# A change to a kernel

A Trainium2 kernel in Tile. Each change is traced through the code before it is run; then its result is given, and at the end why.

## The inputs

From the reference program:

~~~python
D_MODEL = 1024
BATCH = 1
SEQ = 512
DEPTH = 1
PLE_DIM = 256
D_FF = 2816
MLA_HEADS = 8
MLA_NOPE = 64
MLA_ROPE = 32
MLA_QK = MLA_NOPE + MLA_ROPE
MLA_V = 64
MLA_Q_RANK = 256
MLA_KV_RANK = 128
ROPE_THETA = 10000.0
DIFF_HEADS = 4
DIFF_QK = 64
DIFF_V = 2 * DIFF_QK
MIX_WIDTH = MLA_HEADS * MLA_V + DIFF_HEADS * DIFF_V
IN_SIZES = (MLA_Q_RANK, MLA_KV_RANK, MLA_ROPE,
            DIFF_HEADS * 2 * DIFF_QK, DIFF_HEADS * 2 * DIFF_QK, DIFF_HEADS * DIFF_V)
N_IN = sum(IN_SIZES)
IN_OFFSETS = [int(v) for v in np.cumsum(IN_SIZES)[:-1]]
Q_BLOCK = 128
EPS = 1e-6
CHUNK = 64
N_META = 16
HEAD_DIM = 64
ROPE_DIM = HEAD_DIM // 4
ROPE_THETA_2 = 500000.0
SB_HEADS = 8
DSA_HEADS = 8
KV_LATENT = 128
NOPE_DIM = HEAD_DIM - ROPE_DIM
IDX_HEADS = 8
IDX_DIM = 64
TOPK_MAX = 256
N_GROUPS = 4
EXP_PER_GROUP = 8
N_EXPERTS = N_GROUPS * EXP_PER_GROUP
TOP_E = 2
D_EXPERT = 512
EXPERT_BLOCK = 128
NORM_EPS = 1e-6
SB_W = SB_HEADS * HEAD_DIM
DSA_W = DSA_HEADS * HEAD_DIM
def setup_inputs(seed=0):
    out = dict(first_inputs(seed))
    for name, value in second_inputs(seed + 1).items():
        if name != "x":
            out[name + "_2"] = value
    return out
def setup_inputs(seed=0):
    import zlib
    import numpy as np
    out = dict(_drawn_inputs(seed))
    spreads = {}
    factors = {'g_ffn1': 2.9,
     'g_q_lat': 8.0,
     'g_kv_lat': 4.904,
     'g_mla_q': 8.0,
     'g_mla_k': 7.337,
     'g_diff_q': 3.609,
     'g_diff_k': 3.032,
     'g_diff_sub': 3.057,
     'g_ffn2': 3.96,
     'g_ple_in': 6.951,
     'b_ple_gate': 6.067,
     'g_ple_out': 3.373,
     'norm_mix_g_2': 3.454,
     'b_group_2': 48.168,
     'b_router_2': 41.064,
     'norm_final_g_2': 8.1,
     'norm_ffn_g_2': 8.0}
    for name, (base, spread) in spreads.items():
        noise = np.random.default_rng([zlib.crc32(name.encode()), seed]).standard_normal(out[name].shape)
        drawn = base * np.exp(spread * noise) if base else spread * noise
        out[name] = __import__('jax').numpy.asarray(drawn.astype(out[name].dtype))
    for name, factor in factors.items():
        out[name] = (out[name] * factor).astype(out[name].dtype)
    return out
~~~

## The kernel

This version passes the check below. Parts that the changes do not touch are left out, as marked.

~~~python
import math
import numpy as np
import concourse.bass as bass
import concourse.tile as tile
from concourse import mybir
F32 = mybir.dt.float32
F32R = mybir.dt.float32r
I32 = mybir.dt.int32
AF = mybir.ActivationFunctionType
OP = mybir.AluOpType
AX = mybir.AxisListType
PSUM = bass.MemoryType.PSUM
P = 128
T = 512
D = 1024
KC = D // P
FF = 2816
NFC = FF // P
PARTS = (8, 8, 6)
EPS = 1e-6
# ... lines 21 to 27 stand in the diff
CAP = 64
NE = 32
MARK = -3.0e38
NONE = -2.0e38
HD = 4
LAMBDA_INIT = 0.8 - 0.6 * math.exp(0.0)
def _a(w, cols):
    w = np.take(np.asarray(w), cols, axis=1)
# ... lines 36 to 44 left out
def _col(v):
    return np.ascontiguousarray(np.asarray(v).reshape(-1, P).T)
# ... lines 47 to 50 left out
def layout(inp):
    g = {k: np.asarray(v) for k, v in inp.items()}
    L = {}
    L["xT"] = np.ascontiguousarray(g["x"][0].T.reshape(KC, P, T))
    L["pT"] = np.ascontiguousarray(g["p"][0, 0].T.reshape(2, P, T))
    ar = np.arange
    for n in ("1", "2"):
# ... lines 58 to 63 left out
        for kc in PARTS:
            rows.append(_pad1024(_a(wd[k0 * P : (k0 + kc) * P], ar(D))))
            k0 += kc
# ... lines 67 to 88 left out
    kn = np.concatenate([h * 128 + ar(64) for h in range(HM)])
    L["w_kvup"] = np.ascontiguousarray(np.concatenate([wkv[:, kn], wkv[:, kn + 64]], axis=1)[None])
# ... lines 91 to 113 left out
    ang = np.arange(T, dtype=np.float32)[None, :] * inv[:, None]
# ... lines 115 to 123 left out
def _layout2(g, L):
    ar = np.arange
    p = ar(P)
    L["metaT"] = g["meta_tokens_2"].T.reshape(KC, P, NM).transpose(1, 0, 2).reshape(P, KC * NM)
# ... lines 128 to 140 left out
    L["w_ukv"] = np.concatenate([uk.reshape(P, 512), uv.reshape(P, 512)], axis=1)[None]
# ... lines 142 to 189 left out
class HL:
    def __init__(self, hi, lo):
        self.t = (hi, lo)
    def __getitem__(self, key):
        r, i, c = key
        return self.t[i][r, c]
class Prog:
    def __init__(self, tc, I, O, dbg=None, cap=CAP):
        self.tc, self.nc, self.I, self.O, self.dbg = tc, tc.nc, I, O, dbg or {}
# ... lines 199 to 211 left out
            tc.tile_pool(name="ps", bufs=NS, space=PSUM) as self.ps,
# ... lines 213 to 232 left out
    def U(self, name, w=512, dt=F32):
        return (self.ub if name in SHORT else self.ua).tile([P, w], dt, name=name, tag="u")
    def HL(self, name, w=512):
        return HL(self.U(name + "h", w, F32R), self.U(name + "l", w, F32R))
# ... lines 237 to 241 left out
        return self.ps.tile([P, 512], F32, name="pss", tag="s")
    def PT(self):
        return self.pt.tile([P, 512], F32, name="pst", tag="t")
    def setup(self):
        nc, I, base = self.nc, self.I, self.base
        self.g1 = base.tile([P, 82], F32, name="g1")
        nc.sync.dma_start(self.g1, I["g1"])
        self.h = [base.tile([P, T], F32, name=f"h{m}") for m in range(KC)]
# ... lines 250 to 257 left out
    def setup2(self):
        nc, I, base = self.nc, self.I, self.base
# ... lines 260 to 271 left out
        nc.vector.tensor_reduce(acc, sq.rearrange("p (k m) -> p m k", m=NM), axis=AX.X, op=OP.add)
# ... lines 273 to 275 left out
        ps = self.PT()
        nc.tensor.matmul(ps[:NM, 0:1], acc, self.ones, start=True, stop=True)
        v = self.S("mv", 1)
        nc.vector.tensor_scalar(v[:NM], ps[:NM, 0:1], 1.0 / D, EPS, op0=OP.mult, op1=OP.add)
# ... lines 280 to 283 left out
        nc.scalar.copy(self.rbm, ps[:, 16:32])
# ... lines 285 to 294 left out
    def split(self, hl, src, scale=None, rows=slice(0, P), cols=slice(None), lo=None):
        nc = self.nc
        hi, low = hl[rows, 0, cols], hl[rows, 1, cols]
        if scale is None:
            nc.scalar.activation(hi, src, AF.Copy)
            (lo or nc.vector).tensor_sub(low, src, hi.bitcast(F32))
        else:
            nc.scalar.activation(hi, src, AF.Identity, scale=scale)
            nc.vector.scalar_tensor_tensor(low, src, scale, hi.bitcast(F32), op0=OP.mult, op1=OP.subtract)
    def mm3(self, ps, whi, wlo, xhi, xlo, first, last):
        mm = self.nc.tensor.matmul
        mm(ps, whi, xhi, start=first, stop=False)
        mm(ps, whi, xlo, start=False, stop=False)
        mm(ps, wlo, xhi, start=False, stop=last)
    def gemm(self, ps, w, xs, kc, o=0, stride=P, cols=slice(None)):
        a = slice(None)
        for k in range(kc):
            c = slice(o + k * stride, o + k * stride + P)
            self.mm3(ps, w[:, 0, c], w[:, 1, c], xs[k][a, 0, cols], xs[k][a, 1, cols], k == 0, k == kc - 1)
# ... lines 314 to 321 left out
    def rstd(self, acc, n, name):
        nc = self.nc
        ps = self.PT()
# ... lines 325 to 327 left out
        nc.vector.tensor_scalar(v, ps[:, :4], 1.0 / n, EPS, op0=OP.mult, op1=OP.add)
# ... lines 329 to 332 left out
        ps = self.PT()
# ... lines 334 to 336 left out
    def bc2(self, r, w, o):
        nc = self.nc
        e = self.U("bce")
        nc.vector.tensor_copy(e.rearrange("p (i a b) -> p i a b", i=4, a=2),
                              r.rearrange("p (i w) -> p i w", i=4)[:, :, o : o + 2].unsqueeze(3).to_broadcast([P, 4, 2, 64]))
        ps = self.PT()
# ... lines 343 to 345 left out
    def bcast(self, r, name):
        rb = self.U(f"rb_{name}")
        self.nc.scalar.copy(rb, self.bc1(r))
        return rb
    def row_rstd(self, items):
        nc = self.nc
        w = 2 * len(items)
        ps = self.PT()
# ... lines 354 to 361 left out
        nc.vector.tensor_scalar(v, ps[:, : 4 * w], EPS, None, op0=OP.add)
# ... lines 363 to 365 left out
    def norm_prep(self, m, gcol, xs, acc, meta=False):
        nc = self.nc
        o = NM if meta else 0
        hl = self.HL(f"xs{m}", T + o)
        self.split(hl, self.h[m], scale=self.g1[:, gcol + m : gcol + m + 1], cols=slice(o, T + o))
# ... lines 371 to 376 left out
    def ffn(self, n, xs, rb_of, after):
        nc, I = self.nc, self.I
# ... lines 379 to 381 left out
        for part, kc in enumerate(PARTS):
            hid = []
            for _ in range(kc):
# ... lines 385 to 397 left out
                hl = self.HL(f"hid{c}")
                self.split(hl, t2)
                hid.append(hl)
                c += 1
            for m in range(KC):
                w = self.wload(I[f"w_d{n}"][wd], kc * P)
                wd += 1
                py = self.PT()
                self.gemm(py, w, hid, kc)
                nc.vector.scalar_tensor_tensor(self.h[m], py, 0.5, self.h[m], op0=OP.mult, op1=OP.add)
                if part == len(PARTS) - 1 and after is not None:
                    after(m)
    def transposes(self, dst, src, n=4):
        ps = self.PT()
        for i in range(n):
            self.nc.tensor.transpose(ps[:, i * P : (i + 1) * P], src[:, i * P : (i + 1) * P], self.ident)
        self.nc.scalar.copy(dst, ps)
    def block1(self):
        nc, I = self.nc, self.I
        mm = nc.tensor.matmul
# ... lines 418 to 453 left out
        Y_, q_, k_, vd, L_, M_, oT = {}, {}, {}, {}, {}, {}, [None] * 8
# ... lines 455 to 466 left out
        def mark(key, lag=0.0):
            done[key] = self.clock + lag
# ... lines 469 to 545 left out
        def t_wo(w, half, m2, after=None):
# ... lines 547 to 556 left out
        def need(key):
            while key not in done or self.clock < done[key]:
                yield None
        def diff_n(h):
            yield from need(("qk", h))
            r = L_["qk", h]
            for y, o, g, d, n in ((Y_[h][0], 0, gd[:, h : h + 1], q_, "dq"), (Y_[h][1], 2, self.g1[:, GDK : GDK + 1], k_, "dk")):
                t = self.U("dn")
                nc.vector.scalar_tensor_tensor(t, y, g, self.bc2(r, 4, o), op0=OP.mult, op1=OP.mult)
                d[h] = self.HL(n)
                self.split(d[h], t, lo=nc.gpsimd)
                yield 0.4
            del Y_[h]
        def diff_s(h):
# ... lines 571 to 573 left out
            for i in range(4):
                sm, es = [], []
                for e in range(2):
                    ps = self.PS()
                    tk = slice(i * P, (i + 1) * P)
                    r = slice(64 * e, 64 * e + 64)
                    self.mm3(ps, q[r, 0, tk], q[r, 1, tk], k[r, 0, :], k[r, 1, :], True, True)
                    sb = self.U("sb")
                    mn = self.S("mn", 1)
                    nc.vector.tensor_tensor_reduce(out=sb, in0=ps, in1=dist[i], op0=OP.add, op1=OP.min, scale=1.0,
# ... lines 584 to 586 left out
                    nc.scalar.activation(sb, sb, AF.Exp, bias=mn, scale=-(4.0 ** -(h + 1)), accum_out=s)
                    sm.append(s)
                    es.append(sb)
# ... lines 590 to 594 left out
                ai = self.U("ad")
                nc.vector.scalar_tensor_tensor(ai, es[1], cf, es[0], op0=OP.mult, op1=OP.add)
                a.append(ai)
            M_[h] = (a, r1)
        def diff_o(h):
            yield from need(("v", h))
            a, r1 = M_.pop(h)
            po = self.G()
            for j in range(4):
                at = self.U("at")
                self.cols(at, a, j)
                mm(po, vd[h][:, j * P : (j + 1) * P], at, start=j == 0, stop=j == 3)
                yield 1.3
            y = self.U("yo")
            nc.scalar.copy(y, po)
# ... lines 610 to 612 left out
            for i in range(4):
                mm(st[:, i : i + 1], sq[:, i * P : (i + 1) * P], self.cb1[:, 8:9], start=True, stop=True)
# ... lines 615 to 617 left out
            nc.vector.tensor_scalar(m2, m2, EPS, None, op0=OP.add)
# ... lines 619 to 622 left out
        def diff_f(h):
            y, rr = M_.pop(("f", h))
            t = self.U("on")
            nc.vector.scalar_tensor_tensor(t, y, gs[:, 3:4], self.bc1(rr), op0=OP.mult, op1=OP.mult)
            oT[4 + h] = self.HL(f"oT{4 + h}")
            self.split(oT[4 + h], t)
            yield 0.4
        def mla_kr(_):
            yield from need("kr")
# ... lines 632 to 636 left out
            mm(pk, self.cb1[:, 10:138], t, start=True, stop=True)
            krs = self.U("krs")
            nc.scalar.copy(krs, pk)
            L_["kt"] = [[self.HL("kt") for b in range(2)] for e in range(2)]
            for e in range(2):
                r = slice(64 * (1 - e), 64 * (1 - e) + 64)
                for b in range(2):
                    self.split(L_["kt"][e][b], krs[r], rows=r, lo=nc.gpsimd)
            yield 0.8
        def mla_n(p):
            yield from need(("m", p))
            ys, r = Y_.pop(("m", p)), L_["m", p]
            kn = self.U("kn")
            nc.vector.scalar_tensor_tensor(kn, ys[2], self.g1[:, GMKN : GMKN + 1], self.bc2(r, 6, 4), op0=OP.mult, op1=OP.mult)
            yield 0.4
            q_["m", p], k_["m", p] = [], []
            for e in range(2):
                rn, rr = slice(64 * e, 64 * e + 64), slice(64 * (1 - e), 64 * (1 - e) + 64)
                k = L_["kt"][e][p % 2]
                self.split(k, kn[rn], rows=rn, lo=nc.gpsimd)
                t = self.U("mqn")
                nc.vector.scalar_tensor_tensor(t, ys[e], gs[:, e : e + 1], self.bc2(r, 6, 2 * e), op0=OP.mult, op1=OP.mult)
                nc.vector.tensor_tensor(t[rr], t[rr], rtab[rr], op=OP.mult)
                q = self.HL("mq")
                self.split(q, t, lo=nc.gpsimd)
# ... lines 662 to 664 left out
        def mla_s(p):
            sm = self.S("smm", 8)
            aa = []
            for e in range(2):
                q, k = q_["m", p][e], k_["m", p][e]
                a = []
                for i in range(4):
                    ps = self.PS()
                    tk = slice(i * P, (i + 1) * P)
                    self.mm3(ps, q[:, 0, tk], q[:, 1, tk], k[:, 0, :], k[:, 1, :], True, True)
                    mn = self.S("mn", 1)
                    nc.vector.tensor_reduce(mn, ps, axis=AX.X, op=OP.max, negate=True)
                    ai = self.U("am")
                    nc.scalar.activation(ai, ps, AF.Exp, bias=mn, accum_out=sm[:, 2 * i + e : 2 * i + e + 1])
                    a.append(ai)
                    yield 0.65
                aa.append(a)
            r1 = self.S("r1m", 8)
            nc.vector.reciprocal(r1, sm)
            M_["m", p] = (aa, r1)
        def mla_o(p):
            aa, r1 = M_.pop(("m", p))
            po = self.G()
            vm = vd["m", p]
            for j in range(4):
                for e in range(2):
                    at = self.U("at")
                    self.cols(at, aa[e], j)
                    mm(po[64 * e : 64 * e + 64], vm[:, j * P + 64 * e : j * P + 64 * e + 64], at, start=j == 0, stop=j == 3)
                    yield 0.9
            rbh = self.U("rbh")
            nc.scalar.copy(rbh, self.bc2(r1, 2, 0))
            t = self.U("yom")
            nc.vector.tensor_tensor(t, po, rbh, op=OP.mult)
            oT[p] = self.HL(f"oT{p}")
            self.split(oT[p], t)
            yield 0.4
        for k in range(2):
            raw = self.U("praw")
            nc.scalar.dma_start(raw, I["pT"][k])
            hl = self.HL("pT")
            self.split(hl, raw)
# ... lines 707 to 714 left out
        tasks = qkv(1) + qkv(0)[2:] + qkv(2)
        tasks += [(wA[12], lambda w: t_ql(w, 0)), (wA[13], lambda w: t_ql(w, 1)), (wA[14], lambda w: t_kv(w, 0))] + rs("q")
        tasks += a3[:1] + rs("kv") + rb_("q") + a3[1:2] + rb_("kv") + [(wA[15], lambda w: t_kr(w, 0))] + a3[2:]
        tasks += [(I["w_kvup"][0], lambda w: t_wkv(w, 0))]
        tasks += mla(0) + mla(1) + [(I["w_pp"][0], lambda w: t_ple(w, 0))] + mla(2) + mla(3) + [(I["w_pp"][1], lambda w: t_ple(w, 1))]
        tasks += [(I["w_out"][1, m2], lambda w, m2=m2: t_wo(w, 1, m2)) for m2 in range(4)]
        def attention():
            yield from diff_n(0)
            yield from diff_n(1)
            for h in range(4):
# ... lines 725 to 727 left out
                yield from self.zip_(*s)
# ... lines 729 to 737 left out
            for p in range(4):
                yield from self.zip_(mla_s(p), diff_o(3) if p == 0 else mla_o(p - 1))
# ... lines 740 to 745 left out
        self.merge(attention(), self.stream(tasks), 100.0, 140.0)
# ... lines 747 to 763 left out
        for m in range(KC):
# ... lines 765 to 773 left out
            nc.vector.tensor_tensor(self.h[m], self.h[m], u, op=OP.add)
            self.norm_prep(m, 58, self.xs, self.acc5, meta=True)
        self.dump("h1", self.h)
    def stream(self, tasks):
        ws = {}
        def load(i):
            while i < len(tasks) and tasks[i][0] is None:
                i += 1
            if i < len(tasks) and i not in ws:
                ws[i] = self.wload(tasks[i][0])
        load(0)
        for i, (ap, f) in enumerate(tasks):
# ... lines 786 to 788 left out
            yield from f(ws.pop(i, None))
    @staticmethod
    def zip_(*gens):
        gens = list(gens)
        while gens:
            for g in list(gens):
                try:
                    yield next(g)
                except StopIteration:
                    gens.remove(g)
# ... lines 799 to 820 left out
    def cols(self, at, a, j):
        ps = self.PT()
        for i in range(4):
            self.nc.tensor.transpose(ps[:, i * P : (i + 1) * P], a[i][:, j * P : (j + 1) * P], self.ident)
        if j % 2:
            self.nc.scalar.copy(at, ps)
        else:
            self.nc.vector.tensor_copy(at, ps)
    def rope2(self, y, cols, out):
        nc = self.nc
        n = cols.stop - cols.start
        for o, e in ((0, n),) if n <= 512 else ((0, n // 2), (n // 2, n)):
# ... lines 833 to 838 left out
            nc.vector.tensor_tensor(out[:, o:e], out[:, o:e], t, op=OP.add)
    def mixer2(self):
        nc, I = self.nc, self.I
        mm = nc.tensor.matmul
# ... lines 843 to 846 left out
        nc.scalar.copy(rbx[:, NM:], self.bc1(self.rstd(self.acc5, D, "mix2")))
# ... lines 848 to 853 left out
        def mark(key, lag=2.0):
            done[key] = self.clock + lag
        def need(key):
            while key not in done or self.clock < done[key]:
                yield None
        def proj(w, keys=False):
            if not keys:
                ps = self.G()
                for k in range(KC):
                    c = slice(k * P, k * P + P)
                    self.mm3(ps, w[:, 0, c], w[:, 1, c], xs[k][:, 0, NM:], xs[k][:, 1, NM:], k == 0, k == KC - 1)
                    if k % 2:
                        yield 1.3
                y = self.U("y2")
# ... lines 868 to 871 left out
            for o in (0, HF):
                ps = self.G()[:, :HF]
                cs = slice(o, o + HF)
                for k in range(KC):
                    c = slice(k * P, k * P + P)
                    self.mm3(ps, w[:, 0, c], w[:, 1, c], xs[k][:, 0, cs], xs[k][:, 1, cs], k == 0, k == KC - 1)
# ... lines 878 to 881 left out
        def t_kk(w, _):
            yield from proj(w, True)
            L_["ykk"] = L_["y"]
            mark("kk", 1.0)
        def t_qi(w, c):
            yield from proj(w)
            L_["yqi", c] = L_["y"]
            mark(("qi", c), 1.0)
        vmn = self.U("vmn")
        zms, ems = self.U("zms"), self.U("ems")
        qa_, kp_, va, yaf = {}, {}, {}, {}
        def t_qa(w, p):
            yield from proj(w)
            qa_[p] = self.HL("qa")
            self.split(qa_[p], L_["y"], scale=0.125)
        def t_ka(w, p):
            yield from proj(w, True)
            y = L_["y"]
            kp_[p] = self.HL("kp")
            self.split(kp_[p], y[:, NM:], lo=nc.gpsimd)
# ... lines 902 to 908 left out
            mark(("ka", p))
        def t_va(w, p):
            yield from proj(w, True)
            y = L_["y"]
            kam2 = L_.pop(("kam", p))
            ps = self.PT()
            self.mm3(ps, kam2[:, :128], kam2[:, 128:], qa_[p][:, 0, :], qa_[p][:, 1, :], True, True)
            r = slice(32 * p, 32 * p + 32)
            nc.scalar.copy(zms[r], ps[r])
            yield 0.65
            va[p] = self.U("va")
            self.transposes(va[p], y[:, NM:])
            ps = self.PT()
            nc.tensor.transpose(ps[:NM, :P], y[:, :NM], self.ident)
            nc.scalar.copy(vmn[:NM, p * P : p * P + P], ps[:NM, :P])
            mark(("va", p))
            yield 0.6
        vh, kh_, qp_ = [], {}, {}
        def t_ckv(w, _):
            yield from proj(w, True)
            L_["ckv"] = self.HL("ckv", TK)
            self.split(L_["ckv"], L_["y"])
        def t_ukv(wu, _):
            ckv = L_.pop("ckv")
            for p in range(4):
                kh = self.HL("kh", TK)
                pc = slice(p * P, p * P + P)
                for o in (0, HF):
                    cs = slice(o, o + HF)
                    ps = self.G()[:, :HF]
                    self.mm3(ps, wu[:, 0, pc], wu[:, 1, pc], ckv[:, 0, cs], ckv[:, 1, cs], True, False)
                    mm(ps, self.cb2[:, 256:384], kk[:, cs], start=False, stop=True)
                    self.split(kh, ps, cols=cs)
                    yield 0.8
                kh_[p] = kh
            for j in range(5):
                cs = slice(NM + j * P, NM + j * P + P) if j < 4 else slice(0, NM)
                n = P if j < 4 else NM
                ps = self.G()[:n]
                self.mm3(ps, ckv[:, 0, cs], ckv[:, 1, cs], wu[:, 0, 512:], wu[:, 1, 512:], True, True)
                t = self.U("vh")
# ... lines 950 to 955 stand in the diff
            q = self.U("yqb2")
            self.rope2(y, slice(NM, TK), q)
            qp_[p] = self.HL("qp")
            self.split(qp_[p], q, scale=-0.125)
            mark(("qb", p))
            yield 0.9
        gt, zs, z = {}, [], [None] * 8
# ... lines 963 to 967 left out
        def t_up(w, b, m2):
            while len((ya, yb)[b]) < 4:
                yield None
            for c in range(2):
# ... lines 972 to 975 left out
                g = gt.pop(m)
                t = self.U("zz")
                nc.vector.scalar_tensor_tensor(t, g, 1.0, ps, op0=OP.add, op1=OP.mult)
# ... lines 979 to 981 left out
                else:
                    nc.vector.tensor_add(z[m], z[m], g)
                    hl = self.HL("z")
                    self.split(hl, z[m])
# ... lines 986 to 988 left out
        ki = self.HL("ki", TK)
# ... lines 990 to 993 left out
        def idx():
            yield from need("kk")
            self.rope2(L_["ykk"], slice(0, TK), kk)
            yield 0.9
            for e in range(2):
                self.split(ki, kk[:64], rows=slice(64 * e, 64 * e + 64))
            ps = self.PT()
            for i in range(4):
# ... lines 1002 to 1014 stand in the diff
                    for e in range(2):
                        h = 2 * c + e
                        r = slice(64 * e, 64 * e + 64)
# ... lines 1018 to 1024 stand in the diff
                            nc.vector.tensor_scalar(mk[i], rl[:, :n], wc, None, op0=OP.mult)
# ... lines 1026 to 1031 stand in the diff
                if "score" in self.dbg:
                    nc.sync.dma_start(self.dbg["score"][i][:, :n], mk[i])
        def topk():
            for i in (3, 2, 1, 0):
                n = NK[i]
                for _ in range(16):
                    m8 = self.S("m8", 8)
                    nc.vector.max(out=m8, in_=mk[i])
# ... lines 1040 to 1042 left out
                nc.vector.memset(mk[i][:64, n - 64 : n], 1.0e30)
        tk_ = topk()
        def rank(n):
            for _ in range(n):
                next(tk_, None)
        cr = self.cr
        mask = self.cb2[:, 0:128]
# ... lines 1050 to 1067 stand in the diff
            for g in GR:
# ... lines 1069 to 1075 stand in the diff
                nc.scalar.activation(t, t, AF.Ln, bias=self.ones)
                nc.vector.scalar_tensor_tensor(t, z[:, :w], 0.0, t, op0=OP.max, op1=OP.add)
                dmask(t, g)
                if w == 512:
                    s = self.HL("spl")
                    hi, lo = s[:, 0, :], s[:, 1, :]
                else:
                    s = self.U("splz", 512, F32R)
# ... lines 1084 to 1086 left out
                for j in g:
                    c = slice(OFF[j], OFF[j] + T - j * P)
                    spl[h, j] = (hi[:, c], lo[:, c])
                yield w * 0.00128
        def sb_b(h):
            p, e = h // 2, h % 2
            for g in ((1, 3), (2,), (0,)):
                w = W[g]
# ... lines 1095 to 1111 stand in the diff
                h = 2 * p + e
                for j in range(4):
                    for s in range(2):
                        mm(em[:, j * P :], cr[:, NB + 112 - 16 * h : NB + 240 - 16 * h], spl[h, j][s],
                           start=e == 0 and j == 0 and s == 0, stop=e == 1 and j == 3 and s == 1)
                yield 1.1
            r = slice(32 * p, 32 * p + 32)
            nc.vector.tensor_tensor(ems[r], em[r], zms[r], op=OP.add)
        def sb_o(p):
            yield from need(("va", p))
            po = self.G()
            for j in range(4):
                for e in range(2):
                    mm(po[64 * e : 64 * e + 64, j * P :], va[p][:, j * P + 64 * e : j * P + 64 * e + 64], aa.pop((2 * p + e, j)),
                       start=j == 0, stop=j == 3)
            yield 2.2
            yaf[p] = self.U("yaf")
            nc.scalar.copy(yaf[p], po)
            for j in range(4):
                for q in range(2):
                    spl.pop((2 * p + q, j))
        def sb_meta():
            t = self.U("spm")
            nc.scalar.activation(t, zms, AF.Abs)
            nc.scalar.activation(t, t, AF.Exp, scale=-1.0)
            nc.scalar.activation(t, t, AF.Ln, bias=self.ones)
            nc.vector.scalar_tensor_tensor(t, zms, 0.0, t, op0=OP.max, op1=OP.add)
            sm_ = self.HL("spmh")
            self.split(sm_, t)
            rep, bm = self.U("rep"), self.U("bm")
            nc.sync.dma_start(rep[:NM, :P], I["c_rep"])
            nc.sync.dma_start(bm, I["c_bm"])
            ps = self.PT()
            mm(ps, rep[:NM, :P], vmn[:NM], start=True, stop=True)
            vm = self.HL("vmh")
            t = self.U("vmt")
            nc.vector.tensor_tensor(t, ps, bm, op=OP.mult)
            self.split(vm, t)
            L_["vm"], L_["spm"] = vm, sm_
            yield 0.9
        def sb_meta2():
            em = self.PT()
            sm_ = L_["spm"]
            for s in range(2):
                mm(em, cr[:, TRM : TRM + P], sm_[:, s, :], start=s == 0, stop=s == 1)
            t = self.U("am")
            nc.vector.tensor_tensor(t, em, ems, op=OP.add)
            nc.scalar.activation(t, t, AF.Exp)
            am = self.HL("amh")
            self.split(am, t)
            L_["am"] = am
            yield 0.5
        def sb_out():
            am, vm = L_.pop("am"), L_.pop("vm")
            for p in range(4):
                pc = slice(p * P, p * P + P)
                ps = self.PT()
                self.mm3(ps, vm[:, 0, pc], vm[:, 1, pc], am[:, 0, :], am[:, 1, :], True, True)
                t = self.U("yat")
                nc.vector.tensor_tensor(t, ps, yaf[p], op=OP.add)
                hl = self.HL("ya")
                self.split(hl, t)
                ya.append(hl)
                yield 0.7
            self.dump("ya", [t[:, 0, :].bitcast(F32) for t in ya])
# ... lines 1177 to 1182 stand in the diff
            for e in range(2):
                r = slice(64 * e, 64 * e + 64)
                al = []
                for i in (3, 2, 1, 0):
                    n = NK[i]
                    tk = slice(i * P, i * P + P)
                    sb = self.U("sbb", TK)
                    mn = None
                    for o, e_ in segs(n):
                        ps = self.PS()[:, : e_ - o]
                        self.mm3(ps, qp[r, 0, tk], qp[r, 1, tk], kh[r, 0, o:e_], kh[r, 1, o:e_], True, True)
                        m2 = self.S("mn", 1)
                        nc.vector.tensor_tensor_reduce(out=sb[:, o:e_], in0=ps, in1=mk[i][:, o:e_], op0=OP.add, op1=OP.min,
                                                       scale=1.0, scalar=3.0e38 if mn is None else mn, accum_out=m2)
                        mn = m2
                    nc.scalar.activation(sb[:, :n], sb[:, :n], AF.Exp, bias=mn, scale=-1.0,
                                         accum_out=sm[:, 2 * i + e : 2 * i + e + 1])
                    al.insert(0, sb)
# ... lines 1201 to 1205 left out
        def ds_o(p):
            al_, r1 = D_.pop(p)
            po = self.G()
            for j in (4, 0, 1, 2, 3):
                for e in range(2):
# ... lines 1211 to 1213 left out
                    at = self.U("at")
                    if j == 4:
                        for i in range(4):
                            nc.tensor.transpose(pt[:NM, i * P : i * P + P], al_[e][i][:, :NM], self.ident)
                        nc.vector.tensor_copy(at[:NM], pt[:NM])
                        mm(po[pr], vh[4][:NM, pc], at[:NM], start=True, stop=False)
                        yield 0.8
                        continue
                    nq = T - j * P
                    for i in range(j, 4):
                        nc.tensor.transpose(pt[:, (i - j) * P : (i - j + 1) * P], al_[e][i][:, NM + j * P : NM + j * P + P], self.ident)
                    if e:
                        nc.vector.tensor_copy(at[:, :nq], pt[:, :nq])
                    else:
                        nc.scalar.copy(at[:, :nq], pt[:, :nq])
                    mm(po[pr, j * P :], vh[j][:, pc], at[:, :nq], start=False, stop=j == 3)
                    yield 0.9 - 0.2 * j
            rbh = self.U("rbh")
            nc.scalar.copy(rbh, self.bc2(r1, 2, 0))
            yo = self.U("yob")
            nc.vector.tensor_tensor(yo, po, rbh, op=OP.mult)
            hl = self.HL("yb")
            self.split(hl, yo)
            yb.append(hl)
            yield 0.4
        def attention():
# ... lines 1240 to 1242 left out
            for h in range(8):
# ... lines 1244 to 1249 left out
                for d in self.zip_(*g):
# ... lines 1251 to 1255 left out
            yield from self.zip_(sb_sum(3), sb_o(3))
# ... lines 1257 to 1259 left out
            for p in range(4):
                g = [ds_o(p)]
                if p < 3:
                    g.insert(0, ds_s(p + 1))
                if p == 0:
                    g.append(sb_out())
                yield from self.zip_(*g)
            self.dump("yb", [t[:, 0, :].bitcast(F32) for t in yb])
        W2, WU = I["w2A"], I["w_up"]
# ... lines 1269 to 1276 stand in the diff
        self.merge(attention(), self.stream(tasks), 135.0, 180.0)
        self.zs = zs
        self.ups = lambda: self.stream(ups(1))
    def mixer2_out(self):
        nc, I = self.nc, self.I
        mm = nc.tensor.matmul
        self.cm = self.U("cm")
        nc.sync.dma_start(self.cm[:, :420], I["c_moe"][:, :420])
# ... lines 1285 to 1296 left out
        def logits(m):
            for i in range(4):
                tk = slice(i * P, i * P + P)
                mm(self.lps[:, 36 * i : 36 * i + 36], hg[m][:, tk], wrt[:, 36 * m : 36 * m + 36],
# ... lines 1301 to 1306 left out
        def rows(pt):
            hl = self.HL("uh")
            self.split(hl, pt)
            self.uh.append(hl)
        def sums(a, first):
            for i in range(4):
                mm(self.st[:, i : i + 1], a[:, i * P : i * P + P], self.ones, start=first and i == 0, stop=not first and i == 3)
        def gemm(ps, w, ks):
            for k in ks:
                c = slice(k * P, k * P + P)
                z = self.zs[k]
                self.mm3(ps, w[:, 0, c], w[:, 1, c], z[:, 0, :], z[:, 1, :], k == 0, k == KC - 1)
        lead = {}
        for m in range(KC):
# ... lines 1321 to 1326 left out
            for m in (0, 1) if m == 1 else (m,):
# ... lines 1328 to 1338 left out
                nc.vector.scalar_tensor_tensor(self.h[m], ps, 0.5, self.h[m], op0=OP.mult, op1=OP.add)
# ... lines 1340 to 1362 left out
    def experts(self):
        tc, nc, I, cap = self.tc, self.nc, self.I, self.cap
        mm = nc.tensor.matmul
# ... lines 1366 to 1372 left out
        def SM(name):
# ... lines 1374 to 1376 left out
            return spare.pop(0).rearrange("p (i e) -> p i e", i=4)
# ... lines 1378 to 1382 left out
        ts_(v, self.st[:, :4], 1.0 / D, EPS, op0=OP.mult, op1=OP.add)
# ... lines 1384 to 1389 left out
        tt(lg, lg, self.brt.unsqueeze(1).to_broadcast([P, 4, 36]), op=OP.add)
# ... lines 1391 to 1398 left out
        ts_(pen, pen, -1.0, 3.0e38, op0=OP.add, op1=OP.mult)
        tt(elm.rearrange("p i (g e) -> p i g e", g=4), lg[:, :, 4:36].rearrange("p i (g e) -> p i g e", g=4),
           pen.unsqueeze(3).to_broadcast(B5), op=OP.add)
# ... lines 1402 to 1412 left out
        ps = self.PT()
        mm(ps[:, :128], self.cmr[:, 0:128], Mf, start=True, stop=False)
        for i in range(1, 4):
            mm(ps[:, 32 * i : 128], self.cmr[:, 128:256], Mf[:, : 128 - 32 * i], start=False, stop=i == 3)
        rank = ps[:, :128].rearrange("p (i e) -> p i e", i=4)
        rankm = self.rankm = SM("rankm")
        nc.vector.scalar_tensor_tensor(rankm, rank, -4096.0, M.bitcast(F32), op0=OP.add, op1=OP.mult)
        self.dump("rank", [rankm.rearrange("p i e -> p (i e)")])
        def dispatch(g):
# ... lines 1422 to 1433 left out
            for d2 in range(4):
                ps = self.PT()
                for d in (2 * d2, 2 * d2 + 1):
                    for i in range(4):
                        for s in range(2):
                            mm(ps[:, (d % 2) * 256 : (d % 2) * 256 + 256], self.uh[d][:, s, i * P : i * P + P],
# ... lines 1440 to 1443 left out
                else:
                    nc.scalar.copy(t, ps)
                xe.append(t)
                yield
        def gates():
            e2, g0 = self.S("e2"), self.S("g0")
            tt(ge, gl, gm.unsqueeze(2).to_broadcast(B4), op=OP.subtract)
            nc.scalar.activation(ge, ge, AF.Exp)
            red(gsum, ge, axis=AX.X, op=OP.add)
            tt(e2, top[:, :, 1], top[:, :, 0], op=OP.subtract)
            nc.scalar.activation(e2, e2, AF.Exp)
            ts_(e2, e2, 1.0, None, op0=OP.add)
# ... lines 1456 to 1459 left out
            nc.scalar.activation(wa, wa, AF.Exp)
# ... lines 1461 to 1464 left out
        def longest():
            ps = self.PT()
            for i in range(4):
                mm(ps[:, :NE], self.cmr[:, 128:256], M[:, i, :], start=i == 0, stop=i == 3)
# ... lines 1469 to 1472 left out
            self.rv = nc.values_load(cnt[0:1, 0:1], min_val=0, max_val=T)
        def scales(g, ds_):
            ps = self.PT()
            for pr in range(2):
                for i in range(4):
                    o = (i % 2) * 256 + pr * P
                    mm(ps[:, 3 * pr : 3 * pr + 3], ds_[i // 2][:, o : o + P].bitcast(F32), RG[:, i, 2 * g + pr, :],
# ... lines 1480 to 1485 left out
        def up(xe, pr, between):
# ... lines 1487 to 1489 left out
            for o, ps in ((0, pg), (4, pu)):
                for k in range(KC):
                    if k % 2 == 0:
                        between(k // 2)
                    for b in range(2):
                        c = (k % 2) * 256 + pr * P + 64 * b
                        mm(ps[64 * b : 64 * b + 64], xe[k // 2][:, c : c + 64],
# ... lines 1497 to 1511 left out
        def down(hT, wt, sc, pr):
            ys = []
            for n in range(2):
                py = self.PS()
                for k in range(4):
                    for b in range(2):
                        mm(py[64 * b : 64 * b + 64], hT[:, k * P + 64 * b : k * P + 64 * b + 64],
                           wt[8 + 2 * (k // 2) + b][:, (k % 2) * D + n * 512 : (k % 2) * D + n * 512 + 512],
                           start=k == 0, stop=k == 3)
                y = self.HL("ye")
                self.split(y, py, scale=sc[:, 3 * pr + 1 : 3 * pr + 2])
# ... lines 1523 to 1527 left out
        last = None
        for g in range(NE // 4):
            for pr in range(2):
# ... lines 1531 to 1541 left out
                if last is not None:
                    self.combine(*last)
# ... lines 1544 to 1551 left out
                last = down(hT, wt, sc, pr), dT
            if g == 0:
                longest()
            if g == 6:
                self.gfb = [self.U("gfb") for d in range(2)]
                for d in range(2):
# ... lines 1558 to 1560 left out
                    nc.scalar.copy(self.gfb[d], ps)
# ... lines 1562 to 1568 left out
        def turn(n):
            i, d = order[len(banks)]
            ps = n()
            for k in range(4):
                mm(ps[:, k * P : k * P + P], self.h[4 * d + k][:, i * P : i * P + P], self.ident, start=k == 0, stop=False)
# ... lines 1574 to 1577 left out
        self.last = ys, dT
        for n in range(8):
# ... lines 1580 to 1583 left out
            for s in range(2):
                mm(banks[n], dT[:, i * P : i * P + P], ys[d][:, s, :], start=False, stop=s == 1)
        self.final(lambda i, d: banks[4 * d + i])
    def combine(self, ys, dT):
        for m in range(KC):
# ... lines 1589 to 1592 left out
            self.nc.vector.tensor_tensor(self.h[m], self.h[m], ps, op=OP.add)
    def final(self, rows):
# ... lines 1595 to 1599 left out
        for i in range(4):
            v, r = self.S("fv", 1), self.S("fr", 1)
            nc.vector.tensor_tensor(v, ss[:, 2 * i : 2 * i + 1], ss[:, 2 * i + 1 : 2 * i + 2], op=OP.add)
            nc.vector.tensor_scalar(v, v, 1.0 / D, EPS, op0=OP.mult, op1=OP.add)
# ... lines 1604 to 1608 left out
    def overflow(self):
        tc, nc, I, cap = self.tc, self.nc, self.I, self.cap
        mm = nc.tensor.matmul
        ybuf = self.dram.tile([NE * 512, D], F32, name="ybuf")
        rscr = self.dram.tile([NE, P, 4], F32, name="rscr")
        with tc.If(self.rv > cap):
            with tc.tile_pool(name="ow", bufs=1) as ow:
# ... lines 1616 to 1618 left out
                with tc.For_i(0, NE) as ei:
# ... lines 1620 to 1626 left out
                    for b in range(4):
                        rb_ = ow.tile([P, 4], F32, name="rb_")
                        nc.vector.tensor_scalar(rb_, rk, 4096.0 - cap - 128.0 * b, None, op0=OP.add)
# ... lines 1630 to 1633 left out
                        for i in range(4):
                            mm(ps[:, :1], dd[:, i, :].bitcast(F32), self.rn[:, i : i + 1], start=i == 0, stop=i == 3)
# ... lines 1636 to 1638 left out
                        for d2 in range(2):
                            ps = self.PT()
                            for d in range(4):
                                for i in range(4):
                                    for s in range(2):
                                        mm(ps[:, d * P : d * P + P], self.uh[4 * d2 + d][:, s, i * P : i * P + P], dd[:, i, :],
# ... lines 1645 to 1647 left out
                        for o, ps in ((0, pg), (2, pu)):
                            for k in range(KC):
                                mm(ps, xe[:, k, :], wt[o + k // 4][:, (k % 4) * 512 : (k % 4) * 512 + 512],
# ... lines 1651 to 1657 left out
                        for n in range(2):
                            py = self.PS()
                            for k in range(4):
                                mm(py, hT[:, k * P : k * P + P],
# ... lines 1662 to 1714 left out
def kernel(**inputs):
# ... lines 1716 to 1719 left out
    I = {}
    for name, a in arrays.items():
        I[name] = nc.dram_tensor(f"in_{name}", a.shape, mybir.dt.from_np(a.dtype), kind="ExternalInput").ap()
# ... lines 1723 to 1727 left out
~~~

## The check

Each version is built for the chip and then run in the instruction-level simulator with its race detector on. The run must end, and the outputs must be finite and agree with the reference within bounds. A version can fail by a data race, a semaphore race, a deadlock, NaN or inf, wrong values, a read of memory that it has not written, or a refusal by the build. The simulator fills memory that was never written with NaN and refuses most reads of bytes that still belong to an earlier tile. Tile gives a tile its slot at its first write; tiles of one tag take their slots in the order in which the code first writes them, while other ready work may be reordered; a deadlock over slots is found when the kernel is built.

## Change 1, to the kernel above

~~~diff
--- before.py
+++ after.py
@@ -21,7 +21,7 @@
 HM = 8
 NG, NS, NT, NA, NB, NW, NMA, NMB = 3, 3, 2, 41, 27, 3, 6, 6
 LAG = 6.0
-SHORT = set("sbb vh spl splh spll splz sp sa khh khl at rbh yob yah yal hid qah qal kph kpl va ad sb am vd vm yo on bce kn mqn yom dqh dql dkh dkl y".split()) | {
+SHORT = set("sbb vh spl splh spll splz sp sa khh khl at rbh yob yah yal hid qah qal kph kpl va zc ad sb am vd vm yo on bce kn mqn yom dqh dql dkh dkl y".split()) | {
     f"hid{c}{s}" for c in range(NFC) for s in "hl"}
 NM = 16
 TK = T + NM
@@ -950,6 +950,7 @@
                 nc.scalar.copy(t[:n], ps)
                 vh.append(t)
                 yield 0.65
+            mark("kv", 0.0)
         def t_qb(w, p):
             yield from proj(w)
             y = L_["y"]
@@ -1002,13 +1003,16 @@
                 nc.tensor.transpose(ps[:, i * P : i * P + P], kk[:, NM + i * P : NM + i * P + P], self.ident)
             nc.vector.tensor_copy(wi, ps.rearrange("p (i c) -> p i c", i=4)[:, :, 96:104])
             yield 0.5
-            for c in range(4):
+            def prep(c):
                 yield from need(("qi", c))
                 y2 = self.U("yqi2")
                 self.rope2(L_.pop(("yqi", c)), slice(NM, TK), y2)
                 yield 0.9
-                qi = self.HL("qi")
-                self.split(qi, y2)
+                q = self.HL("qi")
+                self.split(q, y2)
+                qi[c] = q
+            def products(c):
+                q = qi.pop(c)
                 for i in (3, 2, 1, 0):
                     n = NK[i]
                     tk = slice(i * P, i * P + P)
@@ -1018,7 +1022,7 @@
                         rl = self.U("relu", TK)
                         for o, oe in segs(n):
                             ps = self.PS()[:, : oe - o]
-                            self.mm3(ps, qi[r, 0, tk], qi[r, 1, tk], ki[r, 0, o:oe], ki[r, 1, o:oe], True, True)
+                            self.mm3(ps, q[r, 0, tk], q[r, 1, tk], ki[r, 0, o:oe], ki[r, 1, o:oe], True, True)
                             nc.scalar.activation(rl[:, o:oe], ps, AF.Relu)
                         wc = wi[:, i, h : h + 1]
                         if h == 0:
@@ -1026,6 +1030,10 @@
                         else:
                             nc.vector.scalar_tensor_tensor(mk[i], rl[:, :n], wc, mk[i], op0=OP.mult, op1=OP.add)
                         yield n * 0.00128
+            qi = {}
+            yield from prep(0)
+            for c in range(4):
+                yield from self.zip_(products(c), *([prep(c + 1)] if c < 3 else []))
             for i in (3, 2, 1, 0):
                 n = NK[i]
                 nc.vector.memset(mk[i][:64, n - 64 : n], NONE)
@@ -1050,18 +1058,18 @@
         GR = ((0,), (1, 3), (2,))
         OFF = {0: 0, 1: 0, 3: 384, 2: 0}
         W = {(0,): 512, (1, 3): 512, (2,): 256}
-        spl, aa = {}, {}
+        spl, aa, zz = {}, {}, {}
         def dmask(t, g):
             if g == (1, 3):
                 t3 = t.rearrange("p (b c) -> p b c", b=4)[:, 0:4:3, :]
                 nc.gpsimd.tensor_tensor(t3, t3, mask.unsqueeze(1).to_broadcast([P, 2, P]), op=OP.mult)
             else:
                 nc.gpsimd.tensor_tensor(t[:, :P], t[:, :P], mask, op=OP.mult)
-        def zmm(z, p, e, j, last):
+        def zmm(z, p, e, j):
             qa, kp = qa_[p], kp_[p]
             r = slice(64 * e, 64 * e + 64)
             kc = slice(j * P, j * P + P)
-            self.mm3(z, kp[r, 0, kc], kp[r, 1, kc], qa[r, 0, j * P :], qa[r, 1, j * P :], True, last)
+            self.mm3(z, kp[r, 0, kc], kp[r, 1, kc], qa[r, 0, j * P :], qa[r, 1, j * P :], True, True)
         def sb_a(h):
             p, e = h // 2, h % 2
             yield from need(("ka", p))
@@ -1069,7 +1077,10 @@
                 w = W[g]
                 z = self.PS()
                 for j in g:
-                    zmm(z[:, OFF[j] : OFF[j] + T - j * P], p, e, j, True)
+                    zmm(z[:, OFF[j] : OFF[j] + T - j * P], p, e, j)
+                zc = self.U("zc")[:, :w]
+                nc.scalar.copy(zc, z[:, :w])
+                zz[h, g] = zc
                 t = self.U("sp")[:, :w]
                 nc.scalar.activation(t, z[:, :w], AF.Abs)
                 nc.scalar.activation(t, t, AF.Exp, scale=-1.0)
@@ -1095,17 +1106,17 @@
                 z = self.PS()
                 for j in g[::-1]:
                     zj = z[:, OFF[j] : OFF[j] + T - j * P]
-                    zmm(zj, p, e, j, False)
-                    for jj in range(3, j - 1, -1):
+                    for jj in range(j, 4):
                         l = cr[:, TRI : TRI + P] if jj == j else cr[:, NEG : NEG + P]
                         for s in range(2):
-                            mm(zj[:, (jj - j) * P :], l, spl[h, jj][s], start=False, stop=jj == j and s == 1)
+                            mm(zj[:, (jj - j) * P :], l, spl[h, jj][s], start=jj == j and s == 0, stop=jj == 3 and s == 1)
                 t = self.U("sa")[:, :w]
-                nc.scalar.activation(t, z[:, :w], AF.Exp)
+                nc.vector.tensor_tensor(t, zz.pop((h, g)), z[:, :w], op=OP.add)
+                nc.scalar.activation(t, t, AF.Exp)
                 dmask(t, g)
                 for j in g:
                     aa[h, j] = t[:, OFF[j] : OFF[j] + T - j * P]
-                yield w * 0.003
+                yield w * 0.002
         def sb_sum(p):
             em = self.PT()
             for e in range(2):
@@ -1177,6 +1188,7 @@
         D_ = {}
         def ds_s(p):
             yield from need(("qb", p))
+            yield from need("kv")
             qp, kh = qp_[p], kh_[p]
             sm = self.S("smm", 8)
             al_ = []
@@ -1269,8 +1281,8 @@
         tasks = [(W2[0], lambda w: t_kk(w, 0))] + [(W2[1 + c], lambda w, c=c: t_qi(w, c)) for c in range(4)]
         for p in range(4):
             tasks += [(W2[5 + 3 * p + s], lambda w, f=f, p=p: f(w, p)) for s, f in enumerate((t_qa, t_ka, t_va))]
-        tasks += [(W2[17], lambda w: t_ckv(w, 0)), (I["w_ukv"][0], lambda w: t_ukv(w, 0))]
-        tasks += [(W2[18 + p], lambda w, p=p: t_qb(w, p)) for p in range(4)]
+        qb = [(W2[18 + p], lambda w, p=p: t_qb(w, p)) for p in range(4)]
+        tasks += [(W2[17], lambda w: t_ckv(w, 0))] + qb[:1] + [(I["w_ukv"][0], lambda w: t_ukv(w, 0))] + qb[1:]
         gates = lambda b: [(W2[22 + 8 * b + m], lambda w, m=m: t_gate(w, b, m)) for m in range(KC)]
         ups = lambda b: [(WU[b, m2], lambda w, m2=m2: t_up(w, b, m2)) for m2 in range(4)]
         tasks += gates(0) + ups(0) + gates(1)
~~~

### Trace

1. The diff, in order.
 - `SHORT` gains "zc", so `U("zc")` draws from `self.ub` (tag "u").
 - `t_ukv` gains `mark("kv", 0.0)` at its end.
 - In `idx`, the loop over c becomes `prep(c)` and `products(c)`, joined by `zip_`, with a dict `qi`. Two "qi" pairs can be live.
 - `zz` is added, and `zmm` loses `last`.
 - `sb_a` copies z from PSUM into `zc`.
 - `sb_b` drops the score matmuls, reverses the order of jj, moves start/stop, adds `zc` on Vector, and yields 0.002 per column.
 - `ds_s` gains `need("kv")`.
 - In the task list, `t_qb(0)` moves in front of `t_ukv`.

2. `idx`: is `qi[c]` always filled before `qi.pop(c)`? `yield from prep(0)` runs to its end and stores `qi[0]`. For c=0, `zip_(products(0), prep(1))` ends only when both generators are removed, so `qi[1]` exists before `products(1)`. A middle trip, c=2, pops `qi[2]` stored during trip 1, and `prep(3)` runs beside it. For c=3 the list is empty. The name `qi` is assigned in `idx` before the first closure body runs. Generators start only at `next`, so no unbound name arises.

3. Is `mk[i]` still written first by h=0? `products(0)` has c=0, e=0, h=0 and takes the `if h == 0` branch, writing `mk[i]` for each i. h=1 and later accumulate. `products(1)` starts after `products(0)` has ended, so the order is that of the old code. `prep` touches only y2, q and rope2's tiles. Its HL pair is a fresh tile, not the pair being read, so Tile tracks the accesses separately.

4. Can `prep(c+1)` hang in `need(("qi", c))`? It yields None while the stream has not marked the key. `t_qi` tasks are tasks 1 to 4, and none of them waits on `idx`. `zip_` passes the None along while `products` advances. The generator `need` in block1 already yields None into `zip_`-driven code in the same way; here the key is also marked unconditionally by `mark(("qi", c), 1.0)`.

5. `sb_a`: does `zc` hold the whole score? For (0,) z is 512 wide from j=0. For (1, 3), j=1 fills 0:384 and j=3 fills 384:512. For (2,) w=256. `nc.scalar.copy(zc, z[:, :w])` reads exactly these written columns. ScalarE may read PSUM and write SBUF. In the (1, 3) group, the j=3 start clears bits over the bank, but j=1's group is already complete, so its data stay. The Trainium skill's PSUM page says that only bits are cleared.

6. `sb_b`, the accumulation flags, is the most delicate place. In these groups the first matmul covers every column that later ones add to.
 - Group (1, 3), reversed: j=3 has only jj=3, s=0 with start, s=1 with stop, over columns 384:512.
 - Then j=1: jj=1, s=0 starts with `zj[:, 0:]`, 384 wide, and `spl[h, 1]` is 384 wide. jj=2 adds to `zj[:, 128:]`, 256 wide; jj=3 adds to `zj[:, 256:]`, 128 wide; stop falls on jj=3, s=1.
 - Group (0,): jj=0 starts over 512 columns, then widths 384, 256, 128.
 - Group (2,): 256, then 128.
 
 The widest product is first because the jj order was reversed to ascending. Had jj stayed descending, the start at jj==j would have come last and wiped bits; `for jj in range(j, 4)` avoids that. The j=1 start clears the bits of columns 384:512 too, but j=3 takes no further matmul, so nothing is lost. The stop lands on a part of the columns; the skill states that `last_mm` has no effect on hardware, and `sb_sum` and `sb_o` stop on a part likewise.

7. Values: the old bank held score plus the TRI and NEG products; the new one holds the products alone and `tensor_tensor(t, zz.pop((h, g)), z[:, :w], op=OP.add)` adds the score in fp32. Each operand set is [128, w], with one SBUF and one PSUM input, inside the limit of one PSUM tensor for VectorE. Exp then runs in place in t on ScalarE, and `dmask` runs on GpSimd with SBUF operands only. The keys match: GR and sb_b's tuple have the same three tuples, so each pop finds its entry and happens once.

8. Does `sb_b` read `spl` or `zz` before `sb_a` ends? Even (1, 3) needs `spl[h, 2]`, made in the last group of `sb_a(h)`. That need existed before the change. The old ordering in the left-out attention loop must already satisfy it, and `zz[h, (0,)]` is written earlier than that.

9. Task order: `t_ckv` stores `L_["ckv"]`; then `t_qb(0)` overwrites `L_["y"]` only, and `t_ukv` pops "ckv". The split into ckv was issued before `t_qb` began. `ds_s(0)` formerly got `kh_[0]` from the order of tasks; now "qb",0 is marked before `t_ukv`. `yield from need("kv")` precedes `kh_[p]`, and the mark comes after all kh and the fifth vh. `ds_o` reads vh after `ds_s(0)`, so it is covered. "kv" is a new key and meets no other use in the printed lines.

10. Slots of `ub`, NB=27: is there room for `zc`? A head makes three `zc` tiles, each living from its `sb_a` group to its `sb_b` group. Beside them a head holds splh/spll twice plus splz, 5 slots, and three "sa". A pair holds qa, kp (4) and va (1). `t_ukv` takes 8 for kh and 5 for vh. In return, `sb_b` no longer reads qa and kp, so those four slots can go free after `sb_a(2p+1)` (and `t_va`) instead of after `sb_b(2p+1)`. With `sb_a` of the next head beside `sb_b` of this one, `zc` stands at about three to four, nearly the same number. `t_ukv`'s 13 slots are asked for one task later, and the shorter yield in `sb_b` moves the attention forward. How many overlap is set by lines 1244 to 1249 and by `merge`, which are left out, so the peak cannot be formed. A deadlock over slots is the open risk, not shown by the printed lines.

11. Slots of `ua`, NA=41: `prep` adds one qi pair and a y2 in flight while the "yqi" tile is popped earlier. Growth is about two or three; the total depends on unseen lines. PSUM: each `PS` tile is filled and read between two yields, so the three banks cannot be held across generators. No SBUF size grows, since slot counts and widths are unchanged.

12. Weighing: flags, coverage, keys and the moved kh dependency all close. The riskiest new access is `zz.pop((h, g))` with its tile held across `sb_a` and `sb_b`; its content is closed by `nc.scalar.copy(zc, z[:, :w])`. The only remaining fault candidate is a slot deadlock in `ub`, offset by qa and kp ending earlier. The forecast is a pass, with deadlock as the alternative.

Verdict before the run: it passes the check (chance of passing: 66 in 100).

### Result

The version read memory that it had not written, or went out of bounds.

~~~text
RuntimeError: Attempt to read data for sbuf tensor zms_8176 (id: 1216) accessed memory that's potentially conflicting with
  - yqi2_8402 (line 234, 
~~~

## Trying a fix

The message refuses a read of `zms_8176`, because bytes of its slot still belong to `yqi2_8402`. Line 234 stands with `yqi2` and is the shared `tile` call in `U`; the message is cut there and names no reader. `zms` is filled 32 rows at a time by `t_va(p)`, so rows not yet copied hold `yqi2`. `sb_sum(p)` reads `zms[r]` with no `need`, and its zip partner `sb_o(p)` waits alone. Cutting `sb_b` from `w * 0.003` to `w * 0.002` likely let `sb_meta` overtake `t_va`. A repair must order the read behind ("va", p). Waiting before the matmuls could let `sb_o` pop `spl` first, so the wait belongs directly before the addition. `sb_meta` reads all of `zms` and `vmn` unguarded and needs ("va", 3).

~~~diff
--- before.py
+++ after.py
@@ -1128,4 +1128,5 @@
                 yield 1.1
             r = slice(32 * p, 32 * p + 32)
+            yield from need(("va", p))
             nc.vector.tensor_tensor(ems[r], em[r], zms[r], op=OP.add)
         def sb_o(p):
@@ -1143,4 +1144,5 @@
                     spl.pop((2 * p + q, j))
         def sb_meta():
+            yield from need(("va", 3))
             t = self.U("spm")
             nc.scalar.activation(t, zms, AF.Abs)
~~~

Each mark ("va", p) follows the copy into `zms[r]` and the write of `vmn`, so both readers now come later in the code than their rows. The matmuls on `spl` keep their order against the pops in `sb_o`. While `sb_sum` waits, `em` holds one of the two `PT` slots; `t_va` uses the other for one short tile at a time. A slot deadlock in `ub` remains the main risk, with another unguarded read in left-out lines. Chance of passing: 77 in 100.

The patched version passed the check.

The run confirms that the two waits together suffice in the simulator; the patched version was not run on a chip. It does not tell which reader failed, and neither hunk was tested alone. The patch cures the fault: the addition in `sb_sum` and the reads in `sb_meta` now follow the copies that they need, while the matmuls of `sb_sum` may still run ahead of the stream. That `sb_o(p)` is the zip partner is printed for p = 3; for the other pairs it is a guess at left-out lines.

## Why change 1 failed

The deciding rule is that Tile orders a read only after writes already traced; the message shows a read of `zms` whose bytes no such write had filled. Before the change, as far as the printed lines show, only the slower pacing kept these reads behind the copies. That the cut in the yield of `sb_b` moved the reader ahead is inferred, since `merge` and most of `attention` are left out. A chip would read the stale rows too, into `ems` if the reader is `sb_sum` and into the `spm` tile if it is `sb_meta` (not run).

The trace in hindsight. No step visited `zms`. Step 1 noted that `sb_b` "yields 0.002 per column", but step 10 used this only for slot counts, with "the shorter yield in `sb_b` moves the attention forward". It was never asked which reads in `attention` rest on pacing alone. Setting the printed `need` calls against the dicts and tiles filled by the stream shows it: `sb_a`, `sb_o` and `ds_s` wait, while `sb_sum` and `sb_meta` did not. Even in `zip_(sb_sum(3), sb_o(3))` the wait in `sb_o` does not hold back `sb_sum`.

Step 8 leaned on the old order that "must already satisfy it"; for `spl` and `zz` this is sound, since `sb_a` and `sb_b` both belong to the attention side and `spl[h, 2]` was needed before the change too. The same argument does not carry over to a read of what the stream writes. Step 9 looked at the order between stream and attention for `kh` and `vh` alone. Step 12's "The only remaining fault candidate is a slot deadlock in `ub`" was therefore false.

Step 10's slot deadlock in `ub` did not appear: the patched version adds only waits to the same tiles and passes.

To carry over. When a change alters yield weights in generators merged by a clock, list every tile that one generator writes and the other reads, and require for each an order that holds whatever the yield weights are, from a `need`, or a polling loop as in `t_up`, on that write or on a later one, or from the program order itself. Where pacing alone orders them, the read may be traced before the write, and Tile then has no write to order it after.
